# A change to a kernel

A Trainium2 kernel in raw Bass. Each change is traced through the code before it is run; then its result is given, and at the end why.

## The inputs

From the reference program:

~~~python
D_MODEL = 1024
BATCH = 1
SEQ = 1024
DEPTH = 1
GRID_W = 64
CTX_LEN = 256
D_MIX = D_MODEL
HG_WIDTH = D_MIX // 2
HG_HEAD_DIM = 128
HG_HEADS = HG_WIDTH // HG_HEAD_DIM
HG_EXPAND = 128
HG_KDIM = HG_HEADS * HG_EXPAND
POOL_WIDTH = D_MIX - HG_WIDTH
POOL_WINDOWS = (2, 4, 8, 16)
POOL_GROUP = POOL_WIDTH // len(POOL_WINDOWS)
IN_COLS = 2 * HG_KDIM + HG_KDIM + 2 * HG_WIDTH + POOL_WIDTH
CHUNK = 64
N_EXPERTS = 32
TOP_K = 4
D_FF = D_MODEL
SWIGLU_LIMIT = 7.0
SWIGLU_ALPHA = 1.702
MOE_BLOCK = 128
EPS = 1e-6
kernel_name = "hybrid_hgrn2_pool_moe_dit_block"
_drawn_inputs = setup_inputs
def setup_inputs(seed: int = 0) -> dict:
    key = jax.random.key(seed)
    ks = jax.random.split(key, 26)
    L, D, E, F = DEPTH, D_MODEL, N_EXPERTS, D_FF
    nrm = lambda k, s, sc: jax.random.normal(k, s, jnp.float32) * sc
    return {
        "x": nrm(ks[0], (BATCH, SEQ, D), 1.0),
        "c": nrm(ks[1], (BATCH, D), 1.0),
        "ctx": nrm(ks[2], (BATCH, CTX_LEN, D), 1.0),
        "c_ctx": nrm(ks[3], (D,), 1.0),
        "w_ada": nrm(ks[4], (L, D, 6 * D), 0.5 / math.sqrt(D)),
        "b_ada": nrm(ks[5], (L, 6 * D), 0.02),
        "g_pre_mix": 1.0 + nrm(ks[6], (L, D), 0.02),
        "g_post_mix": 1.0 + nrm(ks[7], (L, D), 0.02),
        "g_pre_ffn": 1.0 + nrm(ks[8], (L, D), 0.02),
        "g_post_ffn": 1.0 + nrm(ks[9], (L, D), 0.02),
        "w_in": nrm(ks[10], (L, D, IN_COLS), 1.0 / math.sqrt(D)),
        "w_out": nrm(ks[11], (L, D_MIX, D), 1.0 / math.sqrt(D_MIX)),
        "hgrn_lb_logits": nrm(ks[12], (L + 1, 2, HG_KDIM), 0.1),
        "hgrn_norm": 1.0 + nrm(ks[13], (L, HG_WIDTH), 0.02),
        "pool_w": nrm(ks[14], (L, len(POOL_WINDOWS), POOL_GROUP, POOL_GROUP), 1.0 / math.sqrt(POOL_GROUP)),
        "pool_scale": 1.0 + nrm(ks[15], (L, POOL_WIDTH), 0.1),
        "w_router": nrm(ks[16], (L, D, E), 1.0 / math.sqrt(D)),
        "b_router": nrm(ks[17], (L, E), 0.01),
        "w_gate": nrm(ks[18], (L, E, D, F), 1.0 / math.sqrt(D)),
        "b_gate": nrm(ks[19], (L, E, F), 0.01),
        "w_up": nrm(ks[20], (L, E, D, F), 1.0 / math.sqrt(D)),
        "b_up": nrm(ks[21], (L, E, F), 0.01),
        "w_down": nrm(ks[22], (L, E, F, D), 1.0 / math.sqrt(F)),
        "b_down": nrm(ks[23], (L, E, D), 0.01),
    }
def setup_inputs(seed=0):
    import zlib
    import numpy as np
    out = dict(_drawn_inputs(seed))
    spreads = {}
    factors = {'ctx': 6.955,
     'c_ctx': 8.0,
     'g_pre_mix': 3.838,
     'g_post_mix': 3.349,
     'g_post_ffn': 8.0,
     'hgrn_lb_logits': 8.0,
     'hgrn_norm': 5.713,
     'b_router': 3.001,
     'b_gate': 8.0,
     'b_up': 8.0,
     'b_down': 8.0}
    for name, (base, spread) in spreads.items():
        noise = np.random.default_rng([zlib.crc32(name.encode()), seed]).standard_normal(out[name].shape)
        drawn = base * np.exp(spread * noise) if base else spread * noise
        out[name] = __import__('jax').numpy.asarray(drawn.astype(out[name].dtype))
    for name, factor in factors.items():
        out[name] = (out[name] * factor).astype(out[name].dtype)
    return out
~~~

## The kernel

This version passes the check below. Parts that the changes do not touch are left out, as marked.

~~~python
import itertools
from contextlib import ExitStack
import concourse.bass as bass
from concourse import mybir
ALU = mybir.AluOpType
ACT = mybir.ActivationFunctionType
AX_X = mybir.AxisListType.X
F32 = mybir.dt.float32
BF16 = mybir.dt.bfloat16
U32 = mybir.dt.uint32
I32 = mybir.dt.int32
P = 128
# ... lines 13 to 16 left out
TOP_K = 4
# ... lines 18 to 21 left out
BLOCK = 128
GROUP = 32
GROUPS = BLOCK // GROUP
def hybrid_block_kernel(nc, x, c, ctx_tok, c_ctx, w_ada, b_ada, g_pre_mix, g_post_mix, g_pre_ffn,
                        g_post_ffn, w_in, w_out, lb_logits, hgrn_norm, pool_w, pool_scale, w_router,
                        b_router, w_gate, b_gate, w_up, b_up, w_down, b_down, out):
    SEQ, D = x.shape[1], x.shape[2]
    CTX = ctx_tok.shape[1]
    KT = D // P
# ... lines 31 to 34 left out
    NE = w_router.shape[2]
# ... lines 36 to 38 left out
    ITEMS = NE + TOP_K * SEQ // BLOCK - 1
    NTAB = ITEMS + 5
# ... lines 41 to 43 left out
    with ExitStack() as st:
# ... lines 45 to 60 left out
        slot_dram = nc.dram_tensor("slot_rows", [GROUP * NCOL, 2], I32).ap()
# ... lines 62 to 79 left out
        Kd = [r("k_fwd", TOK)[:], r("k_bwd", TOK)[:]]
        Fd = [r("f_fwd", TOK)[:], r("f_bwd", TOK)[:]]
        q_s, o_tok = r("q_sig", SEQ), r("o_tok", TL, P)
        r = region(108, 132)
        sig_f, sig_k = [None, None], [None, None]
        for d in range(2):
            sig_f[d], sig_k[d] = r(f"sig_f{d}", TOK), r(f"sig_nf{d}", TOK)
        q_raw = r("q_raw", SEQ)
        r = region(165, 191)
        states = [r("s_fwd", TL + 1, P), r("s_bwd", TL + 1, P)]
        k_mix = r("k_mix", SEQ)
        kT_sb = [k_mix[:, 0:512], k_mix[:, 512:1024]]
        att, v_tok, sig_g = r("att", TL, P), r("v_tok", NT, P), r("sig_g", TL, P)
        pw_sb = region(191, 193)("pw_sb", NG, P)
        wo_sb = region(0, 32)("w_out", KT, D)
        x1 = region(108, 140)("x1", TL, D)
        r = region(141, 165)
        hx2T = [r("hx2T0", KT, P), r("hx2T1", KT, P)]
        xn_t = [r("xn0", D), r("xn1", D)]
        gain = [None, r("gain_ffn", D)]
        gain[0] = r("gain_mix", D)
        bias_rows = region(185, 187)("bias_rows", 2, QUARTER)
        biasT = region(191, 193)("bias_t", 2 * KT, NE)
        wide_t = region(177, 181)("wide_t", D)
        b_dn = region(173, 177)("b_dn", D, parts=NE)
        wT = region(161, 165)("wT", TL, P, parts=NE)
        r = region(149, 157)
        y0_sb = [r(f"y0_{b}", HALF) for b in range(4)]
        r = region(181, 185)
        y0_sb += [r(f"y0_{b}", HALF) for b in range(4, 6)]
# ... lines 110 to 116 stand in the diff
        cnt, end_e, is_it = r("cnt", NE), r("end_e", NE), r("is_it", NE)
        by_e = r("by_e", 3, NE)
        of_it, tab_it, first_it = r("of_it", 3), r("tab_it", 3), r("first_it", 2)
        tab_diag = r("tab_diag", 3, NTAB)
        r = region(165, 173)
        of_j = r("of_j", TOP_K, NE)
        oh_j = r("oh_j", TL, TOP_K, NE)
        logit, w_full = r("logit", TL, NE), r("w_full", TL, NE)
        mask_bf, cum_bf = r("mask_bf", TL, NE, dt=BF16), r("cum_bf", TL, NE, dt=BF16)
        r = region(187, 189)
        top_v, top_f = r("top_v", TL, 8), r("top_f", TL, TOP_K)
        top_i, w_sum = r("top_i", TL, 8, dt=U32), r("w_sum", TL)
        w_route = r("w_route", TL, TOP_K)
        w_j = r("w_j", TOP_K, NE)
        r = region(189, 191)
        many, of_e = r("many", NE, TL), r("of_e", 3, NE)
        slot_at, slot_row = r("slot_at", TL, TOP_K, dt=U32), r("slot_row", TL, TOP_K, 2, dt=I32)
        mask_f, pos_f = r("mask_f", NE), r("pos_f", TOP_K)
        r = region(0, 64)
        w_gu = r("w_gu_e", 2, KT, D)
        w_dn = region(72, 104)("w_down_e", KT, D)
        y_all = region(0, 32)("y_all", TL, D)
        r = region(141, 149)
        xg, xr = r("xg", GROUPS, QUARTER), r("xr", GROUPS, KT, GROUP)
        r = region(149, 157)
        hT, yrow = r("hT", GROUPS, KT, GROUP), r("yrow", D)
        sig_t = region(161, 165)("sig_t", GROUPS, KT, GROUP)
        xT = region(177, 181)("xT", KT, BLOCK)
        guT = region(181, 189)("gu_t", GROUPS, 2, KT, GROUP)
        r = region(189, 191)
# ... lines 147 to 162 left out
        idx_g, idx_s = r("idx_g", GROUPS, dt=I32), r("idx_s", 1, dt=I32)
        base_row, row_q, base_f = r("base_row", GROUPS, dt=I32), r("row_q", GROUPS), r("base_f", GROUPS)
# ... lines 165 to 316 left out
        xn2_out, y_in = [sem(f"xn2_out{k}") for k in range(2)], [sem(f"y_in{t}") for t in range(TL)]
        logit_psum = sem("logit_psum")
        top_diff, top_exp, mask_ready, cum_ready, pos_psum = (
            sem(n) for n in ("top_diff", "top_exp", "mask_ready", "cum_ready", "pos_psum"))
        diag_tab, tab_psum, tables, logit_read = (sem(n) for n in ("diag_tab", "tab_psum", "tables", "logit_read"))
        gu_in, dn_in = [[sem(f"{m}_in{k}") for k in range(KT)] for m in ("gu", "dn")]
        slot_read, slots_found, slots_begun, slots_put, slots_in = (
            sem(n) for n in ("slot_read", "slots_found", "slots_begun", "slots_put", "slots_in"))
        row_tab_made, gidx_made, sidx_made = sem("row_tab_made"), sem("gidx_made"), sem("sidx_made")
        xg_in, xr_ready, xT_ready = sem("xg_in"), sem("xr_ready"), sem("xT_ready")
        gu_used, gate_ready, gu_evac, sig_ready = (sem(n) for n in ("gu_used", "gate_ready", "gu_evac", "sig_ready"))
        hT_ready, d_used, yr_ready = sem("hT_ready"), sem("d_used"), sem("yr_ready")
        w_full_ready, wT_psum, wT_ready, y0_psum, y0_ready = (
            sem(n) for n in ("w_full_ready", "wT_psum", "wT_ready", "y0_psum", "y0_ready"))
        b_dn_in, y0_out = sem("b_dn_in"), [sem(f"y0_out{b}") for b in range(len(y0_sb))]
        y_added = sem("y_added")
        fin_sq, fin_scaled, fin_dve, fin_pool, out_done = (
            sem(n) for n in ("fin_sq", "fin_scaled", "fin_dve", "fin_pool", "out_done"))
        Y_ZERO = 1
        W_GATE, W_UP, W_DOWN = (w[0].rearrange("e (k p) n -> e p k n", p=P) for w in (w_gate, w_up, w_down))
        def y0_buffer(n):
            return n % len(y0_sb), n // len(y0_sb)
        def rows_begun(eng, bs):
            for b in bs:
                eng.wait_ge(y0_out[b], 16 * sum(y0_buffer(n)[0] == b for n in range(2 * TL)))
        def last_item(eng):
            return eng.value_load(int_n[0:1, 0:1], min_val=NE - 1, max_val=ITEMS - 1)
        def item_before_last(eng):
            return eng.value_load(int_n[0:1, 1:2], min_val=NE - 2, max_val=ITEMS - 2)
        def item_expert(eng, m):
# ... lines 347 to 358 stand in the diff
            return w[bass.ds(e, 1), :, k, :].rearrange("o p n -> p (o n)")
        def apart(eng):
            eng.sem_inc(passed, 1)
        def cols(w):
            return w[0].rearrange("(k p) n -> p k n", p=P)
        def chunk_is_used(eng, n):
            eng.wait_ge(proj_psum, chunks[n][1])
        block = st.enter_context(nc.Block())
        @block.sync
        def _(sp):
            def ring_load(n):
                at = 0
                for w, col, width in chunks[n][0]:
                    sp.dma_start(ring[homes[n]][:, :, at:at + width],
                                 cols(w)[:, :, col:col + width]).then_inc(ring_in[homes[n]], 16)
                    at += width
            for k, (t0, nt, _) in enumerate(XPARTS):
                src = x[0] if t0 < TL else ctx_tok[0]
                lo = t0 % TL * P
                sp.dma_start(x_all[:, t0:t0 + nt, :], src[lo:lo + nt * P, :].rearrange("(t p) d -> p t d", p=P)
                             ).then_inc(x_in[k], 16)
            for n in range(KT):
                ring_load(n)
            for n in range(KT, KT + 2):
                ring_load(n)
            for n in range(KT):
                sp.dma_start(wr_sb[n % 4 * GROUP:(n % 4 + 1) * GROUP, n // 4:KT:2, :],
                             w_router[0, n * P:(n + 1) * P, :].rearrange("(q f) e -> f q e", f=GROUP)
                             ).then_inc(misc_in, 16)
            sp.dma_start(br_sb[:], b_router).then_inc(misc_in, 16)
            sp.wait_ge(consts, 3)
            sp.dma_start(pw_sb[:], pool_w[0].rearrange("g c d -> c g d")).then_inc(misc_in, 16)
            for n in range(KT + 2, len(chunks)):
                chunk_is_used(sp, chunk_before(n))
                ring_load(n)
            sp.wait_ge(proj_psum, last_hx)
            for k in range(KT):
                sp.dma_start(wo_sb[:, k, :], w_out[0, k * P:(k + 1) * P, :]).then_inc(wo_in, 16)
            sp.wait_ge(qk_ready, 16 * (HEADS - 1) + 2)
            sp.wait_ge(diag_psum, 2 * HEADS)
            sp.wait_ge(box_used, NG)
            sp.dma_start(x1[:], x[0].rearrange("(t p) d -> p t d", p=P)).then_inc(x1_in, 16)
            sp.wait_ge(o_psum, 2 * HEADS)
            for m, b in enumerate((b_gate, b_up)):
                rows = b[0].rearrange("e (b j f) -> j e b f", j=4, f=GROUP)
                for j in range(4):
                    sp.dma_start(bias_rows[j * NE:(j + 1) * NE, m, :].rearrange("e (b f) -> e b f", f=GROUP),
# ... lines 406 to 411 stand in the diff
                sp.dma_start(xn_dram[t * P:(t + 1) * P, :], xn_t[t % 2][:]).then_inc(xn2_out[t % 2], 16)
            sp.wait_ge(yx_psum, TL)
            sp.dma_start(b_dn[:], b_down[0]).then_inc(b_dn_in, 16)
            for k in range(KT):
                sp.dma_start(w_gu[:, 0, k, :], W_GATE[0, :, k, :]).then_inc(gu_in[k], 16)
                sp.dma_start(w_gu[:, 1, k, :], W_UP[0, :, k, :]).then_inc(gu_in[k], 16)
            sp.wait_ge(slots_put, 16 * TL * TOP_K)
            for j in range(4):
                sp.dma_start(slot_tab[j * GROUP:(j + 1) * GROUP].rearrange("i c v -> i (c v)"), slot_rows
                             ).then_inc(slots_in, 16)
            sp.wait_ge(tables, 1)
            n_last = last_item(sp)
            with sp.Fori(0, NE - 1) as e:
                last = last_item_of(sp, e)
                for k in range(KT):
                    sp.wait_ge(gu_used, last * KT + (k + 1))
                    sp.dma_start(w_gu[:, 0, k, :], rows_of(W_GATE, e + 1, k)).then_inc(gu_in[k], 16)
                    sp.dma_start(w_gu[:, 1, k, :], rows_of(W_UP, e + 1, k)).then_inc(gu_in[k], 16)
            sp.wait_ge(y_added, n_last * 16 + 16 * (Y_ZERO + 1))
            for t in range(TL):
                sp.dma_start(y_all[:, t, :], y_dram[t * P:(t + 1) * P, :]).then_inc(y_in[t], 16)
            for t in range(TL):
                if t in FIN_POOL:
                    sp.wait_ge(fin_pool, FIN_POOL.index(t) + 1)
                else:
                    sp.wait_ge(fin_dve, sum(u not in FIN_POOL for u in range(t + 1)))
                sp.dma_start(out[0, t * P:(t + 1) * P, :], x1[:, t, :]).then_inc(out_done, 16)
            sp.wait_ge(out_done, 16 * TL)
        @block.gpsimd
        def _(pool):
            count = [0]
            def link(ins):
                count[0] += 1
                ins.then_inc(pool_chain, 1)
                pool.wait_ge(pool_chain, count[0])
# ... lines 447 to 456 left out
            pool.sem_inc(consts, 1)
# ... lines 458 to 474 left out
            for n, tabl in ((GRID_W, cnt_c), (GRID_H, cnt_r)):
                link(G.iota(cnt_t[:, 0:n], pattern=[[1, n]], base=0, channel_multiplier=0,
                            allow_small_or_imprecise_dtypes=True))
                for g, w in enumerate(WINDOWS):
                    link(G.tensor_scalar(tabl[:, g, :], cnt_t[:, 0:n], float(w // 2), float(n), ALU.add, ALU.min))
                    link(G.tensor_scalar(cnt_l[:, 0:n], cnt_t[:, 0:n], float(-(w // 2)), 0.0, ALU.add, ALU.max))
# ... lines 481 to 489 left out
            for q in (3, 2, 1):
                link(G.affine_select(out=row_q[:], in_=row_q[:], compare_op=ALU.is_ge, fill=float(q - 1),
                                     base=-GROUP * q, pattern=[[0, GROUPS]], channel_multiplier=1))
            link(G.iota(spare[:], pattern=[[0, 1]], base=SEQ, channel_multiplier=1,
                        allow_small_or_imprecise_dtypes=True))
            link(G.iota(base_f[:], pattern=[[4 * GROUP, GROUPS]], base=4 * SEQ, channel_multiplier=4,
                        allow_small_or_imprecise_dtypes=True))
            link(G.tensor_scalar(row_q[:], row_q[:], float(1 - 4 * GROUP), None, ALU.mult))
            link(G.tensor_tensor(base_f[:], base_f[:], row_q[:], ALU.add))
            link(G.tensor_copy(base_row[:], base_f[:]))
            pool.sem_inc(consts, 1)
# ... lines 501 to 504 left out
            pool.dma_start(slot_rows, box[0][0:GROUP, 0:2 * NCOL].bitcast(I32)).then_inc(slots_begun, 16)
            pool.wait_ge(slots_begun, 32)
            def put_slots(t):
                pool.wait_ge(slots_found, t + 1)
                for j in range(TOP_K):
                    G.indirect_dma_start(slot_dram, bass.IndirectOffsetOnAxis(ap=slot_at[:, t, j:j + 1], axis=0),
                                         slot_row[:, t, j, :], None).then_inc(slots_put, 16)
            def spread_weights(t):
                link(G.tensor_tensor(w_j[:], oh_j[:, t], slot_row[:, t, :, 1:2].bitcast(F32).to_broadcast([P, TOP_K, NE]),
                                     ALU.mult))
                link(G.tensor_tensor(w_j[:, 0:2, :], w_j[:, 0:2, :], w_j[:, 2:4, :], ALU.add))
                G.tensor_tensor(w_full[:, t, :], w_j[:, 0, :], w_j[:, 1, :], ALU.add).then_inc(w_full_ready, 1)
                pool.wait_ge(w_full_ready, t + 1)
            for t in range(TL):
                put_slots(t)
                spread_weights(t)
            for k in range(2):
                pool.wait_ge(xn2_out[k], 16 * TL // 2)
            pool.wait_ge(slots_in, 16 * 4)
            pool.wait_ge(tables, 1)
            n_last = last_item(pool)
            def gather_begun(m):
                if not (isinstance(m, int) and m < 1):
                    pool.wait_ge(xr_ready, m)
                    apart(pool)
                col = item_column(pool, m)
                G.tensor_tensor(idx_g[:], slot_tab[:, bass.ds(col, GROUPS), 0:1].rearrange("p s o -> p (s o)"),
                                base_row[:], ALU.add).then_inc(gidx_made, 1)
                pool.wait_ge(gidx_made, m + 1)
                apart(pool)
            def gather(g):
                G.indirect_dma_start(xg[:, g, :], None, xn_quarters,
                                     bass.IndirectOffsetOnAxis(ap=idx_g[:, g:g + 1].bitcast(U32), axis=0)
                                     ).then_inc(xg_in, 16)
            def scatter(m):
                col = item_column(pool, m)
                pool.wait_ge(y_added, m * 16 + 16 * Y_ZERO)
# ... lines 542 to 548 stand in the diff
            for m in range(4):
                gather_begun(m)
                for g in range(GROUPS):
                    gather(g)
            pool.wait_ge(row_tab_made, 1)
            rows_begun(pool, range(len(y0_sb)))
            n_before = item_before_last(pool)
            with pool.Fori(0, n_before) as i:
                gather_begun(i + 4)
                for g in range(GROUPS):
                    gather(g)
                scatter(i)
            scatter(n_before)
            scatter(n_last)
            pool.wait_ge(xg_in, n_last * (16 * GROUPS) + 3 * 16 * GROUPS)
            for t in FIN_POOL:
                pool.wait_ge(fin_scaled, t + 1)
                G.tensor_tensor(x1[:, t, :], x1[:, t, :], y_all[:, t, :], ALU.add).then_inc(fin_pool, 1)
        @block.scalar
        def _(act):
            A = nc.scalar
            count = [0]
            def link(ins):
                count[0] += 1
                ins.then_inc(act_chain, 1)
                act.wait_ge(act_chain, count[0])
            def root(n, lo, hi):
                act.wait_ge(var_ready, n + 1)
                A.activation(rs_s[:, lo:hi], rs_v[:, lo:hi], ACT.Sqrt).then_inc(root_ready, 1)
            for row, n, src in ((V_BADA, 48, b_ada), (V_GPM, KT, g_pre_mix), (V_GQM, KT, g_post_mix),
# ... lines 579 to 760 left out
            weights_turned(4, 4)
            for t in range(4, TL):
                first_rows(t)
            def rows_scaled(m):
                act.wait_ge(xr_ready, m + 1)
                if not (isinstance(m, int) and m < 1):
                    act.wait_ge(gu_used, m * KT)
                    apart(act)
                for k in range(KT):
                    last = A.activation(xT[:, k, :].rearrange("p (g i) -> p g i", i=GROUP), xr[:, :, k, :],
                                        ACT.Identity, bias=fm[:, 1, k:k + 1], scale=fm[:, 0, k:k + 1])
                last.then_inc(xT_ready, 1)
            def sigmoid(m):
                act.wait_ge(gate_ready, m + 1)
                A.activation(sig_t[:].rearrange("p g b i -> p g (b i)"),
                             guT[:, :, 0].rearrange("p g b i -> p g (b i)"), ACT.Sigmoid, scale=SWIGLU_ALPHA
                             ).then_inc(sig_ready, 1)
            def weighted_rows(m):
                col = item_column(act, m)
                act.wait_ge(d_used, m * KT + KT)
                act.wait_ge(y_added, m * 16 + 16 * Y_ZERO)
                apart(act)
                for g in range(GROUPS):
                    for j in range(4):
                        js = slice(j * GROUP, (j + 1) * GROUP)
                        last = A.activation(yrow[g * GROUP:(g + 1) * GROUP, j * QUARTER:(j + 1) * QUARTER],
                                            ps[js, 4 + g // 2, g % 2 * QUARTER:(g % 2 + 1) * QUARTER], ACT.Copy,
                                            scale=slot_tab[js, bass.ds(col + g, 1), 1:2].bitcast(F32).rearrange(
                                                "p o s -> p (o s)"))
                last.then_inc(yr_ready, 1)
# ... lines 791 to 796 stand in the diff
            rows_begun(act, range(2, 4))
            with act.Fori(0, n_last) as i:
                e = item_expert(act, i + 1)
                rows_scaled(i + 2)
                sigmoid(i + 1)
                for k in range(KT):
# ... lines 803 to 808 stand in the diff
                for t in range(lo, hi):
                    act.wait_ge(y_in[t], 16)
                    A.activation(wide_t[:], y_all[:, t, :], ACT.Square, accum_out=ssq[:, t:t + 1]).then_inc(fin_sq, 1)
                    act.wait_ge(fin_sq, t + 1)
                root(ROOT_YX + 2 * TL + g, lo, hi)
        @block.vector
        def _(dve):
            V = nc.vector
            count = [0]
            def link(ins):
                count[0] += 1
                ins.then_inc(dve_chain, 1)
                dve.wait_ge(dve_chain, count[0])
            n_root = [0]
            def rsqrt(n, lo, hi, width):
                n = n_root[0]
                n_root[0] += 1
                c_ = slice(lo, hi)
                V.tensor_scalar(rs_v[:, c_], ssq[:, c_], 1.0 / width, EPS, ALU.mult, ALU.add).then_inc(var_ready, 1)
                dve.wait_ge(root_ready, n + 1)
                link(V.reciprocal(rs_s[:, c_], rs_s[:, c_]))
                link(V.tensor_tensor(rs_t[:, c_], rs_s[:, c_], rs_s[:, c_], ALU.mult))
                link(V.tensor_tensor(rs_t[:, c_], rs_t[:, c_], rs_v[:, c_], ALU.mult))
                link(V.tensor_scalar(rs_t[:, c_], rs_t[:, c_], -0.5, 1.5, ALU.mult, ALU.add))
                link(V.tensor_tensor(rstd[:, c_], rs_s[:, c_], rs_t[:, c_], ALU.mult))
            dve.wait_ge(vec_psum, 1)
            V.tensor_copy(vecT[:], ps[:, 7, 0:120]).then_inc(vec_sb, 1)
            dve.wait_ge(vec_sb, 1)
            V.tensor_tensor(lbd[:], vecT[:, V_LB:V_LB + 2 * HEADS], vecT[:, V_LB + 2 * HEADS:V_LB + 4 * HEADS],
                            ALU.subtract).then_inc(lb_diff, 1)
            dve.wait_ge(cond_sig, 1)
# ... lines 840 to 898 left out
            def box_means(g):
# ... lines 900 to 941 left out
                dve.sem_inc(box_used, 1)
# ... lines 943 to 1073 left out
                dve.wait_ge(sq_done, len(XPARTS) + 2 + 2 * t)
                rsqrt(ROOT_YX + 1 + 2 * t, 0, 1, D)
                if t >= 2:
                    dve.wait_ge(xn2_out[t % 2], 16 * (t // 2))
                    dve.wait_ge(xt2_psum, t - 1)
                V.tensor_scalar(xn_t[t % 2][:].rearrange("p (q b f) -> p q b f", q=4, f=GROUP),
                                x1[:, t, :].rearrange("p (b q f) -> p q b f", q=4, f=GROUP), rstd[:, 0:1], None,
                                ALU.mult).then_inc(xn2_ready, 1)
                if t >= 2:
                    choose(t - 2)
                if t >= 3:
                    place(t - 3)
            choose(TL - 2)
            place(TL - 3)
            choose(TL - 1)
            place(TL - 2)
            place(TL - 1)
            link(V.tensor_copy(cnt[:], ps[:, 0, TL * NE:(TL + 1) * NE]))
            link(V.tensor_tensor(many[:], cnt[:].unsqueeze(2).to_broadcast([P, NE, TL]),
                                 slot_const[:, :, 1].unsqueeze(1).to_broadcast([P, NE, TL]), ALU.is_gt))
            link(V.tensor_reduce(out=by_e[:, 1, :], in_=many[:], axis=AX_X, op=ALU.add))
            link(V.tensor_scalar(by_e[:, 1, :], by_e[:, 1, :], 1.0, None, ALU.max))
            link(V.tensor_tensor_scan(end_e[:], ones[:, 0:NE], by_e[:, 1, :], 0.0, ALU.mult, ALU.add))
            link(V.tensor_tensor(by_e[:, 0, :], end_e[:], by_e[:, 1, :], ALU.subtract))
            link(V.scalar_tensor_tensor(out=is_it[:], in0=by_e[:, 1, :], scalar=float(-BLOCK), in1=cnt[:],
                                        op0=ALU.mult, op1=ALU.add))
            link(V.tensor_scalar(by_e[:, 2, :], is_it[:], float(-GROUP), None, ALU.is_le))
            for q in (2, 3):
                link(V.scalar_tensor_tensor(out=by_e[:, 2, :], in0=is_it[:], scalar=float(-q * GROUP),
                                            in1=by_e[:, 2, :], op0=ALU.is_le, op1=ALU.add))
# ... lines 1104 to 1109 stand in the diff
            link(V.tensor_tensor(of_e[:], by_e[:], is_it[:].unsqueeze(1).to_broadcast([P, 3, NE]), ALU.mult))
            link(V.tensor_reduce(out=of_it[:], in_=of_e[:], axis=AX_X, op=ALU.add))
            link(V.tensor_scalar(of_it[:, 0:1], of_it[:, 0:1], -1.0, item, ALU.mult, ALU.add))
            link(V.tensor_scalar(first_it[:, 0:1], of_it[:, 0:1], 0.0, None, ALU.is_equal))
            link(V.tensor_tensor(of_it[:, 1:3], of_it[:, 1:3], first_it[:, 0:1].to_broadcast([P, 2]), ALU.mult))
# ... lines 1115 to 1144 stand in the diff
                                ps[:, 2 * half:2 * half + 2, :].rearrange("p a n -> p (a n)")).then_inc(gu_evac, 1)
                dve.wait_ge(gu_evac, m * 2 + 2)
                both = guT[:].rearrange("p g w b i -> p g (w b) i")
                g, u = (guT[:, :, w].rearrange("p g b i -> p g (b i)") for w in range(2))
                lk(V.tensor_tensor(both, both, biasT[:, :, bass.ds(e, 1)].unsqueeze(1).to_broadcast(
                    [P, GROUPS, 2 * KT, GROUP]), ALU.add))
                V.tensor_scalar(g, g, SWIGLU_LIMIT, None, ALU.min).then_inc(gate_ready, 1)
                lk(V.tensor_scalar(u, u, SWIGLU_LIMIT, -SWIGLU_LIMIT, ALU.min, ALU.max))
                dve.wait_ge(gate_ready, m + 1)
                lk(V.scalar_tensor_tensor(out=u, in0=u, scalar=1.0, in1=g, op0=ALU.add, op1=ALU.mult))
                dve.wait_ge(sig_ready, m + 1)
                if not (isinstance(m, int) and m < 1):
                    dve.wait_ge(d_used, m * KT)
                    apart(dve)
                V.tensor_tensor(hT[:].rearrange("p g b i -> p g (b i)"), u,
                                sig_t[:].rearrange("p g b i -> p g (b i)"), ALU.mult).then_inc(hT_ready, 1)
            def rows_turned(m):
                dve.wait_ge(xg_in, m * (16 * GROUPS) + 16 * GROUPS)
                if not (isinstance(m, int) and m < 1):
                    dve.wait_ge(xT_ready, m)
                V.transpose(xr[:].rearrange("p g b i -> p (g b i)"), xg[:].rearrange("p g c -> p (g c)")
                            ).then_inc(xr_ready, 1)
            rows_turned(0)
            rows_turned(1)
            dve.wait_ge(slots_in, 16 * 4)
            for g in range(GROUPS):
                gs = slice(g * GROUP, (g + 1) * GROUP)
                last = V.tensor_scalar(row_tab[gs, :], slot_tab[gs, g:NCOL:GROUPS, 0], 0.25, spare[gs, 0:1], ALU.mult,
# ... lines 1173 to 1178 stand in the diff
            base = count[0]
            LOOP_LINKS = 3
            with dve.Fori(0, n_last) as i:
                at = [0]
                def lk(ins):
                    at[0] += 1
                    ins.then_inc(dve_chain, 1)
                    dve.wait_ge(dve_chain, i * LOOP_LINKS + (base + at[0]))
# ... lines 1187 to 1192 stand in the diff
                n_tail[0] += 1
                ins.then_inc(dve_chain, 1)
                dve.wait_ge(dve_chain, done + (base + n_tail[0]))
            for g, (lo, hi) in enumerate(FIN):
                dve.wait_ge(fin_sq, hi)
                c_ = slice(lo, hi)
                V.tensor_scalar(rs_v[:, c_], ssq[:, c_], 1.0 / D, EPS, ALU.mult, ALU.add).then_inc(var_ready, 1)
                dve.wait_ge(root_ready, ROOT_YX + 2 * TL + g + 1)
                lk(V.reciprocal(rs_s[:, c_], rs_s[:, c_]))
                lk(V.tensor_tensor(rs_t[:, c_], rs_s[:, c_], rs_s[:, c_], ALU.mult))
                lk(V.tensor_tensor(rs_t[:, c_], rs_t[:, c_], rs_v[:, c_], ALU.mult))
                lk(V.tensor_scalar(rs_t[:, c_], rs_t[:, c_], -0.5, 1.5, ALU.mult, ALU.add))
                lk(V.tensor_tensor(rstd[:, c_], rs_s[:, c_], rs_t[:, c_], ALU.mult))
                for t in range(lo, hi):
                    y = y_all[:, t, :]
                    V.scalar_tensor_tensor(out=y, in0=y, scalar=rstd[:, t:t + 1], in1=gain[1][:], op0=ALU.mult,
                                           op1=ALU.mult).then_inc(fin_scaled, 1)
                    if t not in FIN_POOL:
                        dve.wait_ge(fin_scaled, t + 1)
                        V.tensor_tensor(x1[:, t, :], x1[:, t, :], y, ALU.add).then_inc(fin_dve, 1)
        @block.tensor
        def _(pe):
            T = nc.tensor
            pe.wait_ge(consts, 1)
            pe.wait_ge(vec_in, 160)
            T.transpose(ps[:, 7, 0:120], vec_rows[:], ident[0:120, 0:120]).then_inc(vec_psum, 1)
            pe.wait_ge(cond_ready, 1)
            pe.wait_ge(consts, 2)
            ada_open = []
            def ada_columns():
# ... lines 1223 to 1305 left out
            def queries_of_level(at, w):
                return bass.AP(Q2, at, [[2 * SEQ, P], [2 * w, P // (2 * w)], [SEQ + w, 2], [1, w]])
# ... lines 1308 to 1419 left out
                    pe.wait_ge(proj_evac, window[HEADS])
                    yx(t, K_EARLY)
                    run(range(window[HEADS + 1], len(units)))
                    pe.wait_ge(proj_evac, len(units))
                    yx(t, K_LATE).then_inc(yx_psum, 1)
                elif t < TL:
                    if t >= 2:
                        pe.wait_ge(yx_used, t - 1)
                    yx(t, K_EARLY + K_LATE).then_inc(yx_psum, 1)
                if 1 <= t < TL:
                    turned_rows(t - 1)
                if 2 <= t < TL + 2:
                    logits(t - 2)
                if t >= 3:
                    places(t - 3)
                if t == TL:
                    turned_rows(t - 1)
            pe.wait_ge(cum_ready, TL)
            T.matmul(ps[:, 0, TL * NE:(TL + 1) * NE], ones_bf[:], cum_bf[:, TL - 1, :], start=True, stop=True
                     ).then_inc(pos_psum, 1)
            weights_turned(0, 4)
            for t in range(2):
                first_rows(t)
            pe.wait_ge(diag_tab, 1)
            T.matmul(ps[:, 0, TAB_AT:TAB_AT + 3 * NTAB], ones[:], tab_diag[:].rearrange("p a n -> p (a n)"),
                     start=True, stop=True).then_inc(tab_psum, 1)
            for t in range(2, 4):
                first_rows(t)
            weights_turned(4, 4)
            for t in range(4, TL):
# ... lines 1450 to 1467 stand in the diff
                    for g in groups:
                        for j in range(4):
                            last = T.matmul(
                                ps[j * GROUP:(j + 1) * GROUP, g, :].rearrange("p (w b f) -> p w b f", w=2, f=GROUP),
                                xT[:, k, g * GROUP:(g + 1) * GROUP],
                                w_gu[:, :, k, :].rearrange("p w (b q f) -> p w b q f", q=4, f=GROUP)[:, :, :, j, :],
# ... lines 1474 to 1496 stand in the diff
                                ps[j * GROUP:(j + 1) * GROUP, 4 + g // 2, g % 2 * QUARTER:(g % 2 + 1) * QUARTER],
                                hT[:, g, k, :], w_dn[:, k, j * QUARTER:(j + 1) * QUARTER],
                                start=k == 0 and g % 2 == 0, stop=k == KT - 1, skip_group_check=True)
# ... lines 1500 to 1517 stand in the diff
def kernel(**inputs):
    import numpy as _np
    import concourse.bacc as _bacc
    from concourse import mybir as _mybir
    from concourse.bass_utils import run_bass_kernel_spmd as _run
    nc = _bacc.Bacc("TRN2", target_bir_lowering=False, num_devices=1)
    arrays, args = {}, []
    for name in _INS:
        a = _np.ascontiguousarray(inputs[name])
        arrays[f"in_{name}_dram"] = a
        args.append(nc.dram_tensor(f"in_{name}_dram", a.shape, _mybir.dt.from_np(a.dtype), kind="ExternalInput").ap())
    shape = tuple(inputs["x"].shape)
    args.append(nc.dram_tensor("out_0_dram", shape, _mybir.dt.from_np(_np.dtype("float32")),
                               kind="ExternalOutput").ap())
    hybrid_block_kernel(nc, *args)
    r = _run(nc, [arrays], core_ids=[0])
    return r.results[0]["out_0_dram"]
~~~

## The check

Each version is built for the chip and then run in the instruction-level simulator with its race detector on. The run must end, and the outputs must be finite and agree with the reference within bounds. A version can fail by a data race, a semaphore race, a deadlock, NaN or inf, wrong values, a read of memory that it has not written, or a refusal by the build. The simulator fills memory that was never written with NaN and refuses most reads of bytes that still belong to an earlier tile.

## Change 1, to the kernel above

~~~diff
--- before.py
+++ after.py
@@ -110,7 +110,7 @@
         slot_tab = region(64, 72)("slot_tab", NCOL, 2, dt=I32)
         row_tab = region(169.5, 170.5)("row_tab", NCOL // GROUPS, dt=I32)
         r = region(104, 108)
-        int_e, int_v = r("int_e", NTAB, dt=I32), r("int_v", NTAB, dt=I32)
+        int_e = r("int_e", NTAB, dt=I32)
         int_c, int_q = r("int_c", NTAB, dt=I32), r("int_q", NTAB, dt=I32)
         int_last, int_n = r("int_last", NE, dt=I32), r("int_n", 8, dt=I32)
         tab_v, tab_c, tab_q = r("tab_v", NTAB), r("tab_c", NTAB), r("tab_q", NTAB)
@@ -347,12 +347,12 @@
             if isinstance(m, int) and m == 0:
                 return 0
             return eng.value_load(int_e[0:1, bass.ds(m, 1)], min_val=0, max_val=NE - 1)
-        def item_size(eng, m):
-            return eng.value_load(int_v[0:1, bass.ds(m, 1)], min_val=0, max_val=GROUPS - 1)
+        def rounds(eng):
+            return eng.value_load(int_n[0:1, 2:3], min_val=NE + 2, max_val=ITEMS + 2)
         def item_column(eng, m):
             return eng.value_load(int_c[0:1, bass.ds(m, 1)], min_val=0, max_val=NCOL - GROUPS)
         def item_pair(eng, m):
-            return eng.value_load(int_q[0:1, bass.ds(m, 1)], min_val=0, max_val=16 * NE + 15)
+            return eng.value_load(int_q[0:1, bass.ds(m, 1)], min_val=0, max_val=64 * NE + 63)
         def last_item_of(eng, e):
             return eng.value_load(int_last[0:1, bass.ds(e, 1)], min_val=0, max_val=ITEMS - 1)
         def rows_of(w, e, k):
@@ -406,6 +406,7 @@
                                  rows[j]).then_inc(brow_in, 16)
             sp.wait_ge(gated, 2 * HEADS)
             for k in range(KT):
+                sp.sem_inc(dn_in[k], 16)
                 sp.dma_start(w_dn[:, k, :], W_DOWN[0, :, k, :]).then_inc(dn_in[k], 16)
             for t in range(TL):
                 sp.wait_ge(xn2_ready, t + 1)
@@ -542,7 +543,7 @@
                 apart(pool)
                 G.tensor_copy(idx_s[:], row_tab[:, bass.ds(col >> 2, 1)]).then_inc(sidx_made, 1)
                 pool.wait_ge(sidx_made, m + 1)
-                pool.wait_ge(yr_ready, m + 1)
+                pool.wait_ge(yr_ready, m + 3)
                 apart(pool)
                 G.indirect_dma_start(y_dram, bass.IndirectOffsetOnAxis(ap=idx_s[:].bitcast(U32), axis=0), yrow[:],
                                      None, compute_op=ALU.add).then_inc(y_added, 16)
@@ -791,6 +792,7 @@
             act.wait_ge(tables, 1)
             act.wait_ge(slots_in, 16 * 4)
             n_last = last_item(act)
+            act.sem_inc(yr_ready, 2)
             rows_scaled(0)
             rows_scaled(1)
             sigmoid(0)
@@ -803,6 +805,7 @@
                     act.wait_ge(d_used, i * KT + (k + 1))
                     act.dma_start(w_dn[:, k, :], rows_of(W_DOWN, e, k)).then_inc(dn_in[k], 16)
                 weighted_rows(i)
+            act.sem_inc(xT_ready, 1)
             weighted_rows(n_last)
             A.activation(rs_s[:, 0:1], rs_v[:, 0:1], ACT.Sqrt)
             for g, (lo, hi) in enumerate(FIN):
@@ -1104,6 +1107,7 @@
             item = slot_const[:, 0, 0:1]
             link(V.tensor_scalar(is_it[:], end_e[:], item, None, ALU.is_le))
             link(V.tensor_reduce(out=tab_it[:, 0:1], in_=is_it[:], axis=AX_X, op=ALU.add))
+            V.tensor_scalar(first_it[:, 1:2], tab_it[:, 0:1], float(NE - 1), None, ALU.is_le)
             link(V.tensor_scalar(tab_it[:, 0:1], tab_it[:, 0:1], float(NE - 1), None, ALU.min))
             link(V.scalar_tensor_tensor(out=is_it[:], in0=by_e[:, 0, :], scalar=item, in1=is_it[:], op0=ALU.is_le,
                                         op1=ALU.subtract))
@@ -1115,30 +1119,33 @@
             link(V.scalar_tensor_tensor(out=of_it[:, 0:1], in0=of_it[:, 0:1], scalar=-1.0, in1=of_it[:, 1:2],
                                         op0=ALU.add, op1=ALU.add))
             link(V.tensor_scalar(tab_it[:, 1:2], of_it[:, 0:1], float(GROUPS), None, ALU.mult))
-            link(V.tensor_scalar(tab_it[:, 2:3], of_it[:, 2:3], -1.0, 3.0, ALU.mult, ALU.add))
+            link(V.tensor_scalar(tab_it[:, 2:3], of_it[:, 2:3], -1.0, float(GROUPS), ALU.mult, ALU.add))
+            link(V.tensor_tensor(tab_it[:, 2:3], tab_it[:, 2:3], first_it[:, 1:2], ALU.mult))
             V.tensor_tensor(tab_diag[:], ident[:, 0:NTAB].unsqueeze(1).to_broadcast([P, 3, NTAB]),
                             tab_it[:].unsqueeze(2).to_broadcast([P, 3, NTAB]), ALU.mult).then_inc(diag_tab, 1)
             link(V.tensor_scalar(end_e[:], end_e[:], -1.0, None, ALU.add))
             link(V.tensor_copy(int_last[:], end_e[:]))
             link(V.tensor_copy(int_n[:, 0:1], end_e[:, NE - 1:NE]))
-            link(V.tensor_scalar(int_n[:, 1:2], end_e[:, NE - 1:NE], -1.0, None, ALU.add))
+            V.tensor_scalar(int_n[:, 1:2], end_e[:, NE - 1:NE], -1.0, None, ALU.add)
+            link(V.tensor_scalar(int_n[:, 2:3], end_e[:, NE - 1:NE], 3.0, None, ALU.add))
             dve.wait_ge(tab_psum, 1)
             t_e, t_c, t_v = (ps[:, 0, TAB_AT + k * NTAB:TAB_AT + (k + 1) * NTAB] for k in range(3))
             V.tensor_copy(int_e[:], t_e)
-            V.tensor_copy(int_v[:], t_v)
             V.tensor_copy(tab_v[:], t_v)
             link(V.tensor_copy(tab_c[:], t_c))
-            V.scalar_tensor_tensor(out=tab_q[:], in0=t_e, scalar=float(GROUPS), in1=tab_v[:], op0=ALU.mult, op1=ALU.add)
+            V.scalar_tensor_tensor(out=tab_q[:], in0=t_e, scalar=64.0, in1=tab_v[:], op0=ALU.mult, op1=ALU.add)
             link(V.scalar_tensor_tensor(out=tab_c[:], in0=t_e, scalar=float(SEQ // GROUP), in1=tab_c[:], op0=ALU.mult,
                                         op1=ALU.add))
             V.tensor_scalar(int_c[:], tab_c[:], float(NCOL - GROUPS), None, ALU.min)
-            link(V.tensor_scalar(tab_q[:], tab_q[:], 4.0, 16.0, ALU.mult, ALU.add))
-            V.tensor_tensor(int_q[:, 0:NTAB - 2], tab_v[:, 0:NTAB - 2], tab_q[:, 2:NTAB], ALU.add).then_inc(tables, 1)
+            link(V.tensor_scalar(tab_q[:], tab_q[:], 64.0, None, ALU.add))
+            V.tensor_copy(int_q[:, 0:2], tab_q[:, 0:2])
+            V.scalar_tensor_tensor(out=int_q[:, 2:NTAB], in0=tab_v[:, 0:NTAB - 2], scalar=8.0, in1=tab_q[:, 2:NTAB],
+                                   op0=ALU.mult, op1=ALU.add).then_inc(tables, 1)
             dve.wait_ge(tables, 1)
             def swiglu(m, lk):
                 e = item_expert(dve, m)
                 if not (isinstance(m, int) and m < 1):
-                    dve.wait_ge(hT_ready, m)
+                    dve.wait_ge(hT_ready, m + 1)
                 dve.wait_ge(gu_used, m * KT + KT)
                 for half in range(2):
                     V.transpose(guT[:, 2 * half:2 * half + 2].rearrange("p g w b i -> p (g w b i)"),
@@ -1173,6 +1180,7 @@
                                        ALU.add)
             last.then_inc(row_tab_made, 1)
             rows_begun(dve, range(len(y0_sb)))
+            dve.sem_inc(hT_ready, 1)
             swiglu(0, link)
             rows_turned(2)
             n_last = last_item(dve)
@@ -1187,6 +1195,7 @@
                 swiglu(i + 1, lk)
                 rows_turned(i + 3)
                 assert at[0] == LOOP_LINKS
+            dve.sem_inc(gu_evac, 2)
             done = n_last * LOOP_LINKS
             n_tail = [0]
             def lk(ins):
@@ -1450,18 +1459,19 @@
                 first_rows(t)
             def gate_up(m, loaded, size):
                 pe.wait_ge(xT_ready, m + 1)
-                if not (isinstance(m, int) and m < 1):
-                    pe.wait_ge(gu_evac, m * 2)
+                pe.wait_ge(gu_evac, m * 2)
                 apart(pe)
-                with pe.If(size > 1):
-                    with pe.If(size == 3):
+                with pe.If(size > 2):
+                    with pe.If(size == 4):
                         gate_up_of(loaded, (2, 3), False)
                     with pe.Else():
                         gate_up_of(loaded, (2,), False)
-                with pe.If(size > 0):
+                with pe.If(size > 1):
                     gate_up_of(loaded, (0, 1), True)
                 with pe.Else():
-                    gate_up_of(loaded, (0,), True)
+                    with pe.If(size > 0):
+                        gate_up_of(loaded, (0,), True)
+                    apart(pe)
             def gate_up_of(loaded, groups, ends):
                 for k in range(KT):
                     pe.wait_ge(gu_in[k], loaded)
@@ -1474,23 +1484,24 @@
                                 start=k == 0, stop=k == KT - 1)
                     if ends:
                         last.then_inc(gu_used, 1)
-            def down(m, size):
-                pe.wait_ge(hT_ready, m + 1)
-                if not (isinstance(m, int) and m < 1):
-                    pe.wait_ge(yr_ready, m)
+            def down(n, size):
+                pe.wait_ge(hT_ready, n)
+                pe.wait_ge(yr_ready, n)
                 apart(pe)
+                with pe.If(size > 2):
+                    with pe.If(size == 4):
+                        down_of(n, (2, 3), False)
+                    with pe.Else():
+                        down_of(n, (2,), False)
                 with pe.If(size > 1):
-                    with pe.If(size == 3):
-                        down_of(m, (2, 3), False)
-                    with pe.Else():
-                        down_of(m, (2,), False)
-                with pe.If(size > 0):
-                    down_of(m, (0, 1), True)
+                    down_of(n, (0, 1), True)
                 with pe.Else():
-                    down_of(m, (0,), True)
-            def down_of(m, groups, ends):
+                    with pe.If(size > 0):
+                        down_of(n, (0,), True)
+                    apart(pe)
+            def down_of(n, groups, ends):
                 for k in range(KT):
-                    pe.wait_ge(dn_in[k], m * 16 + 16)
+                    pe.wait_ge(dn_in[k], n * 16)
                     for g in groups:
                         for j in range(4):
                             last = T.matmul(
@@ -1500,18 +1511,12 @@
                     if ends:
                         last.then_inc(d_used, 1)
             pe.wait_ge(tables, 1)
-            n_last, n_before = last_item(pe), item_before_last(pe)
-            size = item_size(pe, 0)
+            n_rounds = rounds(pe)
             pe.wait_ge(y0_ready, 2 * TL)
-            gate_up(0, 32, size)
-            e, size = item_expert(pe, 1), item_size(pe, 1)
-            gate_up(1, e * 32 + 32, size)
-            with pe.Fori(0, n_before) as i:
-                pair = item_pair(pe, i)
-                down(i, pair & 3)
-                gate_up(i + 2, (pair >> 4) * 32, (pair >> 2) & 3)
-            down(n_before, item_size(pe, n_before))
-            down(n_last, item_size(pe, n_last))
+            with pe.Fori(0, n_rounds) as n:
+                pair = item_pair(pe, n)
+                down(n, (pair >> 3) & 7)
+                gate_up(n, (pair >> 6) * 32, pair & 7)
 _INS = ["x", "c", "ctx", "c_ctx", "w_ada", "b_ada", "g_pre_mix", "g_post_mix", "g_pre_ffn", "g_post_ffn", "w_in",
         "w_out", "hgrn_lb_logits", "hgrn_norm", "pool_w", "pool_scale", "w_router", "b_router", "w_gate", "b_gate",
         "w_up", "b_up", "w_down", "b_down"]
~~~

### Trace

**Step 1. Hunks in order.**
- `int_v` leaves region 104–108.
- `item_size` is dropped. `rounds` reads `int_n[0:1, 2:3]`, and the bound on `int_q` grows to `64 * NE + 63`.
- SP adds 16 to each `dn_in[k]` before the first `w_dn` load.
- `scatter` waits for `yr_ready` at `m + 3`.
- ACT adds 2 to `yr_ready` before `rows_scaled(0)`.
- ACT adds 1 to `xT_ready` after its loop.
- DVE writes `first_it[:, 1:2]`, sizes become 0..4, and `int_n[:, 2:3]` and `int_q` are built differently.
- `swiglu` waits for `hT_ready` at `m + 1`. DVE adds 1 to `hT_ready` before `swiglu(0)` and 2 to `gu_evac` after its loop.
- PE: one loop over rounds runs `down(n)` for item n-2, then `gate_up(n)`. A size of 0 skips the work.

**Step 2. Sizes.** `by_e[:, 2]` counts missing groups, 0 to 3. An expert with no rows has `is_it` = -128 and gives 3. The size is 4 minus that, so 1 to 4. For items past the last, the count of `end_e <= item` is 32, so `is_le 31` gives 0 and the product gives size 0. `first_it[:, 1:2]` reads `tab_it[:, 0:1]` before the `min` overwrites it. Later linked instructions lie between its write and its read in the new multiply. `first_it` has two columns, and the other printed uses touch only column 0. Sizes are right.

**Step 3. The packed word.** `tab_q` = 64e + v, then +64, so `int_q[n]` = 64(e+1) + 8·v[n-2] + v[n]. Columns 0 and 1 come from the plain copy, where the down size is 0. The maximum is 64·32 + 32 + 4 = 2084, under 2111. `pair & 7`, `(pair >> 3) & 7` and `pair >> 6` decode it. Columns 66 and 67, unwritten before, are now written. `tab_v` is written unlinked, but `link(V.tensor_copy(tab_c[:], t_c))` follows before `tab_q` reads it; the linked `tab_c` update follows the first `tab_q` write. `tables` rises on the last instruction of that queue, so the earlier unlinked writes have finished. The scalar_tensor_tensor on `t_e` has one PSUM tensor input, and the new `int_q` one has none. All of this is legal.

**Step 4. Round count.** `end_e[NE-1]` is n_last after the decrement, and +3 gives n_last+3. Its range is 34 to 65, equal to `NE + 2` and `ITEMS + 2` with ITEMS = 63. The last index is at most 64, below NTAB = 68. The write to `int_n[:, 1:2]` is unlinked, but the linked write follows it and every reader waits for `tables`.

**Step 5. First rounds on PE.** Round 0: `hT_ready >= 0`, `yr_ready >= 0`, size 0, so no matmul and no `dn_in` wait. Then `xT_ready >= 1`, `gu_evac >= 0`, and `gate_up` waits `gu_in[k] >= 32`. `gu_used` becomes 8.
Round 1: `hT_ready >= 1` comes from the DVE `sem_inc`, and `yr_ready >= 1` from ACT's 2. Could either addition wait on round 1? DVE reaches its own after `rows_turned(1)`, which needs `xT_ready >= 1` from `rows_scaled(0)`, and after the y0 DMAs. ACT's comes before `rows_scaled(0)`. Neither needs round 1. `gate_up(1)` needs `xT_ready >= 2`, for which ACT waits `gu_used >= 8`, and `gu_evac >= 2` from `swiglu(0)`.
Round 2: `hT_ready >= 2` is the initial 1 plus `swiglu(0)`. `yr_ready >= 2` is the initial 2. `dn_in[k] >= 32` is SP's 16 plus the whole first load. The first trips run.

**Step 6. A middle trip, n = 20, item 18 down.** `hT_ready` is m+2 after `swiglu(m)`, so 20 means `swiglu(18)`. `yr_ready` is m+3 after `weighted_rows(m)`, so 20 means rows 17 have left banks 4 and 5. `dn_in >= 320` is 16 + 16 + 18·16, the load for item 18. `scatter(18)` waits for 21, exactly `weighted_rows(18)`. `swiglu(18)` waits `hT_ready >= 19`, its own previous one, and still waits `d_used >= 144`, which item 17 gives. `gate_up(20)` needs `gu_evac >= 40`, from `swiglu(19)`. The order of down and gate_up is that of the old loop.

**Step 7. Last rounds, L = n_last.** ACT's loop runs `rows_scaled` up to L+1, so `xT_ready` is L+2, and the addition makes L+3. Round L+1 downs item L-1, then `gate_up(L+1)` waits `xT_ready >= L+2` and `gu_evac >= 2L+2`, with size 0. `rows_scaled(L+1)` needs `gu_used >= 8(L+1)`, which rounds 0..L supply. Round L+2 downs item L with `hT_ready >= L+2` and `yr_ready >= L+2`, from `weighted_rows(L-1)`. Then it waits `xT_ready >= L+3` and `gu_evac >= 2L+4`; both additions come without waiting for round L+2's end. ACT's `weighted_rows(L)` needs `d_used` = 8(L+1), reached. No circular wait appears.

**Step 8. Is ACT's late `sem_inc(xT_ready, 1)` ordered after `rows_scaled(L+1)`?** The Trainium skill's PSUM page says a sequencer-only increment waits just for dispatch of earlier engine work. ACT waits for no completion of that activation. So on paper the addition could stand in for it at PE's `xT_ready >= L+2`. The data consequence: `gate_up(L+1)` has size 0 and reads no `xT`. DVE's `rows_turned(L+2)` overwrites `xr` after `swiglu(L)` waited `sig_ready >= L+1`; sigmoid(L) lies behind `rows_scaled(L+1)` in ACT's FIFO, so `xr` is safe. What remains is a same-engine ambiguity of increments. In addition, the stage through `d_used` and `weighted_rows(L-1)` separates the two widely in time. This is a residual risk only.

**Step 9. The other additions.** `gu_evac` +2 follows DVE's own `gu_evac >= 2L+2` wait, so it is ordered. The `hT_ready` and `yr_ready` additions precede every other increment of theirs. `dn_in[k]` gets 16 from SP before its first DMA. The Trainium skill's DMA page advises that a DMA semaphore be 0 at first use; here the value is a whole 16, every wait is a multiple of 16, and ACT's next load on it follows `d_used`. No partial count can satisfy a wait early. The printed lines show no builder rule against it.

**Step 10. Branches and counts.** Size 1 takes the outer Else and the inner If with `ends` True; size 2 takes (0, 1); 3 adds (2,); 4 adds (2, 3). Each real item therefore raises `gu_used` and `d_used` by 8, and empty rounds by 0. `swiglu` still uses three links, so LOOP_LINKS holds. No printed use of `int_v` or `item_size` remains.

**Step 11. Weighing.** Counts, ranges and buffer ownership agree in the first, middle and last rounds. The riskiest new access is the down of item n-2 on `w_dn` and `hT`, closed by `pe.wait_ge(dn_in[k], n * 16)` and `pe.wait_ge(hT_ready, n)`. The main doubt is a semaphore complaint over `xT_ready`, then over the preloaded `dn_in`. The forecast is a pass.

Verdict before the run: it passes the check (chance of passing: 72 in 100).

### Result

The version failed with a semaphore race.

~~~text
SemaphoreRace: Activation (I-2384) increments semaphore 210:xT_ready from 48 to 49 and is not ordered after PE (I-7031)'s wait for it >= 48, which can be met by Activation (I-2167) (incremented it to 48) and also by this update: on hardware the wait may pass after either.
~~~

## Trying a fix

Step 8 found it. I-2384 is `act.sem_inc(xT_ready, 1)`, I-2167 likely `rows_scaled(L+1)`'s increment, I-7031 PE's wait in round L+1, with L = 46. ACT must observe 48 before adding; that also orders the addition for DVE's `rows_turned(L+2)`, which waits for 48.

~~~diff
--- before.py
+++ after.py
@@ -806,4 +806,5 @@
                     act.dma_start(w_dn[:, k, :], rows_of(W_DOWN, e, k)).then_inc(dn_in[k], 16)
                 weighted_rows(i)
+            act.wait_ge(xT_ready, n_last + 2)
             act.sem_inc(xT_ready, 1)
             weighted_rows(n_last)
~~~

The new wait counts ACT's own n_last + 2 scalings, so the addition comes after every increment that PE and DVE counted. The last scaling was issued earlier and its inputs do not need the addition, so no cycle forms. The `gu_evac` addition already follows such a wait. The remaining risk is a second fault in the last round, which the message may have hidden, or an unseen rule about the preloaded `dn_in`. A pass is likely. Chance of passing: 88 in 100.

The patched version passed the check.

The run confirms that this one wait was enough for the check; the patched version was not run on a chip. The patch cures the race and keeps the whole change. It only holds the addition, and ACT's lines after it, until the last `rows_scaled` has completed; `sigmoid(L)` and `weighted_rows(L-1)` are still issued before the wait. "ACT must observe 48 before adding" is too strong: an addition ordered after PE's wait, through a `d_used` wait for 376, would also do.

## Why change 1 failed

The check's rule: an increment that a `>=` wait did not count, but that could also meet it, must be ordered after that wait, or after the increments it counted. Before the change, `rows_scaled(m)` waited for `gu_used >= m * KT`, which PE supplies only after its wait for `xT_ready >= m`. The bare addition had no such wait. By the code only the checker objects: the empty round reads no `xT`, PE's last round needs both increments, and DVE's `rows_turned(L+2)`, which also waits for 48, comes after the `sig_ready` wait that step 8 names.

The trace in hindsight. Step 8 found the right increment and wait, then closed it with "separates the two widely in time" and "residual risk only". `weighted_rows(L-1)` does not stand behind PE's wait: `down(n, ...)` comes before `gate_up(n, ...)` in each round, so the `d_used` value of 8L that releases ACT exists before PE waits for `xT_ready >= L+2`. Harmless data does not answer a semaphore race, which the check refuses by itself.

Step 9 holds where it says "`gu_evac` +2 follows DVE's own `gu_evac >= 2L+2` wait, so it is ordered". That puts the addition after the counted increments, which suffices, and it is the order that the `xT_ready` addition lacked.

Step 9's doubt about the preloaded `dn_in` is in lines the repair leaves alone, and the patched version passes.

To carry over. When an increment is added to a semaphore, find every `>=` wait that does not count it but that it could also meet, and require a chain to the new increment from that wait, or from the increments it counts, even where the waiter's round does no work.
